# A change to a kernel

A Trainium2 kernel in raw Bass. Each change is traced through the code before it is run; then its result is given, and at the end why.

## The inputs

From the reference program:

~~~python
D_MODEL = 1024
BATCH = 1
SEQ = 2048
DEPTH = 1
CHUNK = 64
Q_BLOCK = 128
A_HEADS = 4
A_DH = D_MODEL // 16
B_HEADS = 8
B_DH = D_MODEL // 16
IDX_HEADS = 16
IDX_DH = 64
TOPK_MAX = 256
D_FF = 4 * D_MODEL
EPS = 1e-6
D_MIX = A_HEADS * 2 * A_DH + B_HEADS * B_DH
IN_SIZES = (A_HEADS * 2 * A_DH, A_HEADS * 2 * A_DH, A_HEADS * 2 * A_DH,
            B_HEADS * B_DH, B_DH, B_DH,
            IDX_HEADS * IDX_DH, IDX_DH, IDX_HEADS)
N_IN = sum(IN_SIZES)
kernel_name = "hybrid_diffattn_dsa_adaln_block"
_drawn_inputs = setup_inputs
def setup_inputs(seed: int = 0) -> dict:
    key = jax.random.key(seed)
    ks = jax.random.split(key, 16)
    nrm = jax.random.normal
    f32 = jnp.float32
    return {
        "x": nrm(ks[0], (BATCH, SEQ, D_MODEL), f32),
        "c": nrm(ks[1], (BATCH, D_MODEL), f32),
        "norm1_g": 1.0 + 0.02 * nrm(ks[2], (DEPTH, D_MODEL), f32),
        "norm2_g": 1.0 + 0.02 * nrm(ks[3], (DEPTH, D_MODEL), f32),
        "w_ada": nrm(ks[4], (DEPTH, D_MODEL, 6 * D_MODEL), f32) * D_MODEL ** -0.5,
        "b_ada": 0.02 * nrm(ks[5], (DEPTH, 6 * D_MODEL), f32),
        "w_in": nrm(ks[6], (DEPTH, D_MODEL, N_IN), f32) * D_MODEL ** -0.5,
        "lam_q1": 0.1 * nrm(ks[7], (DEPTH, A_DH), f32),
        "lam_k1": 0.1 * nrm(ks[8], (DEPTH, A_DH), f32),
        "lam_q2": 0.1 * nrm(ks[9], (DEPTH, A_DH), f32),
        "lam_k2": 0.1 * nrm(ks[10], (DEPTH, A_DH), f32),
        "subln_g": 1.0 + 0.02 * nrm(ks[11], (DEPTH, 2 * A_DH), f32),
        "w_out": nrm(ks[12], (DEPTH, D_MIX, D_MODEL), f32) * D_MIX ** -0.5,
        "w_ff1": nrm(ks[13], (DEPTH, D_MODEL, D_FF), f32) * D_MODEL ** -0.5,
        "w_ff2": nrm(ks[14], (DEPTH, D_FF, D_MODEL), f32) * D_FF ** -0.5,
        "final_g": 1.0 + 0.02 * nrm(ks[15], (D_MODEL,), f32),
    }
def setup_inputs(seed=0):
    import zlib
    import numpy as np
    out = dict(_drawn_inputs(seed))
    spreads = {}
    factors = {'norm2_g': 10.555,
     'lam_q1': 37.576,
     'lam_k1': 59.432,
     'lam_q2': 33.307,
     'lam_k2': 53.107,
     'subln_g': 7.725,
     'final_g': 7.947}
    for name, (base, spread) in spreads.items():
        noise = np.random.default_rng([zlib.crc32(name.encode()), seed]).standard_normal(out[name].shape)
        drawn = base * np.exp(spread * noise) if base else spread * noise
        out[name] = __import__('jax').numpy.asarray(drawn.astype(out[name].dtype))
    for name, factor in factors.items():
        out[name] = (out[name] * factor).astype(out[name].dtype)
    return out
~~~

## The kernel

This version passes the check below. Parts that the changes do not touch are left out, as marked.

~~~python
import math
from contextlib import ExitStack
import concourse.bass as bass
from concourse import mybir
F32 = mybir.dt.float32
F32R = mybir.dt.float32r
I32 = mybir.dt.int32
U8 = mybir.dt.uint8
I8 = mybir.dt.int8
ALU = mybir.AluOpType
ACT = mybir.ActivationFunctionType
AX = mybir.AxisListType
P = 128
SEQ = 2048
# ... lines 15 to 18 left out
GT = 512
NG = SEQ // GT
DH = 64
A_HEADS, B_HEADS, I_HEADS = 4, 8, 16
# ... lines 23 to 25 left out
R_AQ, R_AK, R_AV, R_BQ, R_BK, R_BV, R_IQ, R_IK, R_IW = 0, 512, 1024, 1536, 2048, 2112, 2176, 3200, 3264
# ... lines 27 to 33 left out
TOPK_ROUNDS = 24
# ... lines 35 to 46 left out
PLACES = dict(score=0.03, read=-3.29, exp=66.07, combine=-2.58, turn=-0.11, turned=-79.89, pv=0.26, out=-108.45,
              back=-88.77, backed=66.65, bias=38.40, search=-35.69, fetch=-21.49, keep=31.52, store=-45.68,
# ... lines 49 to 56 left out
class Scratch:
    def __init__(self, nc):
        def t(name, shape):
            return nc.dram_tensor("dram_" + name, shape, F32, kind="Internal").ap()
        self.proj = t("proj", [CT * P // DH, 2, DH, SEQ])
        self.by_part = self.proj.rearrange("(c m) r p t -> c (m r p) t", m=2)
# ... lines 63 to 71 left out
KEY_TILES = [*range(R_AK // P, R_AK // P + 4), R_BK // P, CT - 1]
def stores_of(tile):
    return 4 if tile in KEY_TILES else 1
def store_tile(eng, scr, tile, tok, hi, lo, both, s):
# ... lines 76 to 78 left out
    for part, src in enumerate((hi, lo)):
        for half in range(2):
            eng.dma_start(scr.proj[tile * P // DH + half, part, :, tok],
# ... lines 82 to 89 left out
class Rest:
    def __init__(self, raw, hi, lo):
        self.raw, self.hi, self.lo = raw, hi, lo
class Stored:
    def __init__(self, s_st, each, s_gate):
        self.s_st, self.each, self.s_gate = s_st, each, s_gate
    def wait(self, eng):
        for n, s in enumerate(self.s_st):
            eng.wait_ge(s, self.each(n))
        eng.wait_ge(self.s_gate, 16)
class Early:
    def __init__(self, nc, over):
        def sb(name, shape, dt=F32):
            return over.enter_context(nc.sbuf_tensor("early_" + name, shape, dt))
        self.va = sb("va", [P, NB, 512])
        self.vb = sb("vb", [P, NB, DH])
        self.kb = sb("kb", [P, SEQ], F32R)
        self.table = sb("table", [P, SEQ])
        self.second = sb("second", [P, SEQ])
        self.queries = sb("queries", [P, QU, 2, 2, 2, P], F32R)
        self.diagonal = sb("diagonal", [P, GT])
        self.low = sb("low", [P, GT])
        self.ka = sb("ka", [P, 2 * A_HEADS, SEQ], F32R)
# ... lines 113 to 118 stand in the diff
                     lam_q1, lam_k1, lam_q2, lam_k2):
    EC = 6 * DM // GT
    FIRST_CHUNKS = (2, 3, 0, 1)
    CHUNKS = FIRST_CHUNKS + tuple(range(4, EC))
    KH = KT // 2
    B_SH1, B_SC1, B_G1, B_SH2, B_SC2, B_G2 = range(0, 6 * KT, KT)
    VEC, TURNED = 64, 256
    ada_view = w_ada[0].rearrange("(p k) e -> p k e", k=KT)
    w_view = w_in[0].rearrange("(k p) e -> p k e", p=P)
    x_view = x[0].rearrange("(g t p) d -> g p t d", p=P, t=GT // P)
    TG = GT // P
    EV = 2
    WS = 3
    PB = 3
    EARLY = 3
    ADA_FROM = EARLY * NG - 2
    NI = len(INDEX_TILES)
    def stored_by(n):
        return sum(16 * stores_of(INDEX_TILES[order[m][0]]) for m in range(n % EV, n, EV))
    order = [(i, g) for g in range(NG) for i in range(EARLY)]
    order += [(i, g) for i in range(EARLY, NI) for g in range(NG)]
    through = [1 + max(n for n, (i, _) in enumerate(order) if i == tile) for tile in range(NI)]
    with ExitStack() as ctx:
        def sb(name, shape, dt=F32):
            return ctx.enter_context(nc.sbuf_tensor(name, shape, dt))
        def sem(name):
            return ctx.enter_context(nc.semaphore(name))
# ... lines 146 to 226 left out
        with nc.Block(no_gpsimd_drain=True) as block:
# ... lines 228 to 289 left out
            def _(act):
# ... lines 291 to 321 left out
                def first_parts(g, ks):
                    for k in ks:
                        n = g * KT + k
                        if k % 2:
# ... lines 326 to 329 left out
                            nc.scalar.activation(u[:, 1, :], tps[:, k % 4, :], ACT.Identity, bias=keep.cols[:, 1, k:k + 1],
# ... lines 331 to 513 left out
            def _(pe):
                def unit(n, i, g):
# ... lines 516 to 549 left out
                    columns(at)
                turn(0, 0, (0,))
                columns(3)
                turn(0, 0, (1,))
                turn(0, 1)
                for n, (i, g) in enumerate(order):
                    if ada_after(n - 3) is not None:
                        columns(ada_after(n - 3))
                    if n == len(order) - 1:
                        pe.wait_ge(s_gc, 1)
                        nc.tensor.matmul(cps[:, TURNED:TURNED + P], gcol[:], keep.ident[:], start=True,
                                         stop=True).then_inc(s_gt, 1)
                    if i < EARLY:
                        if g == 0:
                            pe.wait_ge(s_wlo, i + 1)
                        unit(n, i, g)
                        part = i - 1 if g == 0 else i
                        if g + 1 < NG and part in (0, 1):
                            turn(g + 1, part)
                    else:
                        pe.wait_ge(s_wlo, i + 1)
                        unit(n, i, g)
    return Stored(s_st, lambda n: stored_by(len(order) - len(order) % EV + n), s_gate)
REST_TILES = list(range(INDEX_TILES[0]))
# ... lines 574 to 579 stand in the diff
    WINDOW, RISES, FALLS = 3.413, 0.87, 0.42
    def __init__(self, half, again):
        self.clock = dict(PE=0.0, ACT=0.0, DVE=0.0, Q=0.0)
        self.half, self.again, self.window, self.used, self.before = half, again, 0.0, 0.0, None
    def close_window(self):
        used = self.used / self.WINDOW
        self.half = used <= self.RISES if self.half else used < self.FALLS
        self.window += self.WINDOW
        self.used = 0.0
    def run(self, job, begin):
        cost = job.cost
        if job.engine == "PE":
            sparse_pv = job.kind == "pv" and job.group.sparse
            after_sparse_pv = self.before is not None and self.before.kind == "pv" and self.before.group.sparse
            if job.kind == "score":
                cost += self.again if self.before is not None and self.before.kind == "score" else 0.0
            elif sparse_pv and after_sparse_pv:
                self.clock["PE"] -= 0.1
                begin = max(begin - 0.1, self.clock["PE"])
            elif sparse_pv:
                begin += 0.09
            self.before = job
            while begin >= self.window + self.WINDOW:
                self.close_window()
# ... lines 604 to 613 left out
class Step:
    def __init__(self, kind, engine, cost, late, key, after=(), **fields):
        self.kind, self.engine, self.cost, self.late, self.key = kind, engine, cost, late, key
        self.after, self.begin, self.end, self.seen, self.of = list(after), None, None, None, None
        self.block, self.k, self.head, self.c = (fields.get(x) for x in ("block", "k", "head", "c"))
        self.width, self.unit, self.r, self.on_act = (fields.get(x) for x in ("width", "unit", "r", "on_act"))
# ... lines 620 to 622 left out
def indexing_streams():
# ... lines 624 to 630 left out
    last_of_unit, read, added = {}, [], []
    for k, b in enumerate(range(2, NB)):
# ... lines 633 to 635 left out
        for h in range(I_HEADS):
            for c in range(chunks):
                width = min(SCH, length - c * SCH)
                unit = k * (I_HEADS // 2) + h // 2
                more = dict(block=b, k=k, head=h, c=c, width=width, unit=unit, n=n, chunks=chunks)
                key = k + h / I_HEADS
                after = [(read[n - 2], 0.0)] if n >= 2 else []
                if unit not in last_of_unit and unit >= IQU:
                    after.append((last_of_unit[unit - IQU], 3.1))
                score = put("index", Step("score", "PE", max(0.165, 0.887 * width / 1000), 0.163, key, after, **more))
                last_of_unit[unit] = score
                relu = put("relu", Step("relu", "ACT", 0.048 + 0.836 * width / 1000, 0.12, key,
                                        [(score, 0.0)] + ([(added[n - 2], 0.0)] if n >= 2 else []), **more))
                once = 0.13 + 1.04 * width / 1000 if h else 0.1 + 0.55 * width / 1000
                add = put("add", Step("add", "DVE", once, 0.09, key,
                                      [(relu, 0.0)] + [(x, 0.0) for x in (freed[k - 3:k - 2] if k >= 3 else [])], **more))
# ... lines 652 to 658 left out
        more = dict(block=b, k=k)
        last = put(chain, Step("start", "DVE", 0.16 + 1.045 * size, 0.06, k + 1, [(add, 0.0)], n=n, **more))
        last = put(chain, Step("steps", "DVE", 0.85, 0.08, k + 1, [(last, 0.0)], **more))
        for r in range(TOPK_ROUNDS):
# ... lines 663 to 665 left out
            last = put(chain, Step("count", "ACT" if on_act else "DVE",
                                   (0.277 if on_act else 0.13) + (0.834 if on_act else 1.045) * size, 0.1 if on_act else 0.083,
                                   where, after, r=r, on_act=on_act, **more))
            lower = (r + 1) % 8 == 7
            last = put(chain, Step("judge", "DVE", 0.505 if lower else 0.314, 0.08, where, [(last, 0.0)], r=r, on_act=on_act,
                                   last=lower, **more))
        for part, cost in enumerate((0.47 + 1.045 * size, 0.19 + 1.045 * size, 0.19 + 2.085 * size,
                                     0.25 + 1.045 * size, 0.09 + 1.045 * size)):
            after = [(last, 0.0)] + ([(freed[k - 1], 0.0)] if part == 1 and k else [])
            last = put(chain, Step("mask", "DVE", cost, 0.08, k + 1 + ROUNDS + INDEX_MASK, after, part=part, **more))
        freed.append(last)
        masks.append(put("kept_mask", Step("kept_mask", "Q", 0.55, 3.0, k + 1 + ROUNDS, [(last, 0.0)], **more)))
# ... lines 678 to 716 left out
        after = [(loads[n // 4], 0.0), (copies[n - 4] if n >= 4 else ends[len(REST_TILES) * NG - 4 + n], 0.0)]
# ... lines 718 to 721 left out
def indexing_plan():
# ... lines 723 to 725 left out
    def ready(job):
        seen, t = engines.SEEN[job.engine], 0.0
        if job.kind == "score" and job.unit < IQU:
            t = FIRST_LOADS
        for other, more in job.after:
            if other.seen is None:
                return None
            t = max(t, other.seen + more + seen)
# ... lines 734 to 761 left out
def indexing(nc, keep, scr, w_in, ht_hi, ht_lo, rest, before, early):
    w_view = w_in[0].rearrange("(k p) e -> p k e", p=P)
    plan, streams = indexing_plan()
    early_units = [rows for rows, _, _ in attention_units(attention_plan()[0])][:EARLY_UNITS]
    units = []
    for job in streams["index"]:
        if job.unit == len(units):
            units.append([job.block, job.head, 0])
        units[job.unit][2] = job.n + 1
    evacs = streams["evac"]
    stores = [sum(1 if e.tile in FULL_TILES else stores_of(e.tile) for e in evacs[:n + 1] if e.n % 2 == n % 2) for n in range(len(evacs))]
    with ExitStack() as ctx:
        def sb(name, shape, dt=F32):
            return ctx.enter_context(nc.sbuf_tensor(name, shape, dt))
        def sem(name):
            return ctx.enter_context(nc.semaphore(name))
# ... lines 778 to 797 left out
        tk = sb("tk", [P, 2, 8])
        sps = ctx.enter_context(nc.psum_tensor("isps", [P, 2, SCH], F32))
        ps = ctx.enter_context(nc.psum_tensor("r_ps", [P, 4, GT], F32))
        s_k = sem("s_ki_in")
        s_iwt = sem("s_iw_in")
        s_iwp = sem("s_iw_turned")
        s_iw = sem("s_iw")
        s_q = [sem(f"s_q_in{n}") for n in range(IQU)]
        s_qk = sem("s_scores")
        s_relu = sem("s_relu2")
        s_acc = sem("s_index_summed")
        s_thr = [sem(f"s_threshold{n}") for n in range(2)]
        s_cnt = [sem(f"s_counted{n}") for n in range(2)]
        s_mask = sem("s_masked")
        s_mst = [sem(f"s_mask_stored{n}") for n in range(2)]
        s_kept = [sem(f"s_rank_kept{n}") for n in range(3)]
        s_v = sem("s_dve_chain2")
        s_w = sem("s_rest_w_in")
        s_whi = sem("s_rest_w_hi")
        s_wlo = sem("s_rest_w_lo")
        s_mm = sem("s_rest_products")
        s_ehi = sem("s_rest_evac_hi")
        s_elo = sem("s_rest_evac_lo")
        s_st = [sem(f"s_rest_stored{n}") for n in range(2)]
        s_sc = sem("s_rest_scales")
        s_vin = [sem(f"s_values_in{n}") for n in range(5)]
        s_vt = sem("s_values_turned")
# ... lines 825 to 830 stand in the diff
        def sparse_rows(g):
            return early.ka[:, NG, g * GT:(g + 1) * GT] if g else early.ka[:, EARLY_KEYS - 1, GT:2 * GT]
        iw_rows = [ranks[n][0:I_HEADS, 0:SEQ - 2 * P] for n in (1, 2)]
        with nc.Block(no_gpsimd_drain=True) as block:
            @block.sync
            def _(sp):
                def load_unit(n):
                    b, head, _ = units[n]
                    if n >= IQU:
                        sp.wait_ge(s_qk, units[n - IQU][2])
                    row = R_IQ // DH + head
                    view = scr.by_part[row // 2, :, b * P:(b + 1) * P].rearrange("(x p) q -> p x q", p=DH)
                    for half in range(2):
                        sp.dma_start(iq[half * DH:(half + 1) * DH, n % IQU].rearrange("p r m q -> p (r m) q").bitcast(F32),
                                     view).then_inc(s_q[n % IQU], 16)
                before.wait(sp)
                load_unit(0)
                sp.dma_start(ki[:].bitcast(F32), scr.proj[R_IK // DH].rearrange("r p t -> (r p) t")).then_inc(s_k, 16)
                for part, dst in enumerate(iw_rows):
                    sp.dma_start(dst, scr.proj[R_IW // DH, part, 0:I_HEADS, 2 * P:SEQ]).then_inc(s_iwt, 16)
                for n in range(1, len(units)):
                    load_unit(n)
            @block.gpsimd
            def _(pool):
                def load_w(i):
                    tile = REST_TILES[i]
                    if i >= 2:
                        pool.wait_ge(s_wlo, i - 1)
                    pool.dma_start(w_raw[:], w_view[:, :, tile * P:(tile + 1) * P]).then_inc(s_w, 16)
                stored = [0, 0]
                kept = [0, 0, 0]
                def load_values(n):
                    if n == 0:
                        pool.wait_ge(s_mm, len(evacs))
                        for m in range(2):
                            pool.wait_ge(s_st[m], 16 * stored[m])
                    if n < NG:
                        pool.dma_start(early.ka[:, n, GT:].bitcast(F32).rearrange("p (c t) -> p c t", t=GT),
                                       scr.av[0:3 * P, n * GT:(n + 1) * GT].rearrange("(c p) t -> p c t", p=P)
                                       ).then_inc(s_vin[n], 16)
                    if n == 0:
                        pool.dma_start(early.low[:], scr.av[3 * P:, 0:GT]).then_inc(s_vin[0], 16)
                    elif n < NG:
                        tok = slice(n * GT, (n + 1) * GT)
                        pool.dma_start(early.kb[:, tok].bitcast(F32), scr.av[3 * P:, tok]).then_inc(s_vin[n], 16)
                    else:
                        for g in range(NG):
                            tok = slice(g * GT, (g + 1) * GT)
                            pool.dma_start(sparse_rows(g).bitcast(F32),
# ... lines 880 to 897 stand in the diff
                        pool.dma_start(early.rank[:, a:b], scr.ranks[0, :, a:b]).then_inc(s_rank_ahead, 16)
                def places():
                    nc.gpsimd.iota(early.second[:].bitcast(I32), pattern=[[1, SEQ]], base=P - SEQ - (P - 1),
                                   channel_multiplier=0).then_inc(s_place, 1)
                    nc.gpsimd.iota(early.diagonal[:, 0:P].bitcast(I32), pattern=[[-1, P]], base=-(P - 1),
                                   channel_multiplier=2).then_inc(s_place, 1)
                    pool.wait_ge(s_place, 2)
                    nc.gpsimd.tensor_copy(early.table[:], early.second[:].bitcast(I32)).then_inc(s_place, 1)
                    nc.gpsimd.tensor_copy(early.diagonal[:, P:2 * P],
                                          early.diagonal[:, 0:P].bitcast(I32)).then_inc(s_place, 1)
                for job in plan:
                    if job.kind == "store" and job.tile in FULL_TILES:
                        pool.wait_ge(s_ehi, job.n + 1)
                        row = (job.tile - FULL_TILES[0]) * P
                        pool.dma_start(scr.av[row:row + P, job.g * GT:(job.g + 1) * GT],
                                       ev_hi[:, job.n % 2, :].bitcast(F32)).then_inc(s_st[job.n % 2], 16)
                        stored[job.n % 2] += 1
                    elif job.kind == "store":
                        pool.wait_ge(s_elo, job.after[0][0].n_lo)
                        store_tile(pool, scr, job.tile, slice(job.g * GT, (job.g + 1) * GT), ev_hi[:, job.n % 2, :],
                                   ev_lo[:, job.n % 2, :], ev[:, job.n % 2], s_st[job.n % 2])
                        stored[job.n % 2] += stores_of(job.tile)
                    elif job.kind == "kept_mask":
                        pool.wait_ge(s_mask, job.k + 1)
                        length = P * (job.block + 1)
                        pool.dma_start(scr.masks[job.block, :, 0:length],
                                       below[:, job.k % 2, 0:length]).then_inc(s_mst[job.k % 2], 16)
                    elif job.kind == "keep":
                        pool.wait_ge(s_acc, job.n)
                        length = P * (job.block + 1)
                        pool.dma_start(scr.ranks[job.block - SPLIT, :, 0:length],
                                       ranks[job.k % 3][:, 0:length]).then_inc(s_kept[job.k % 3], 16)
                        kept[job.k % 3] += 1
                    elif job.kind == "weights":
                        load_w(job.n)
                    elif job.kind == "vload":
                        load_values(job.n)
                    elif job.kind == "ahead":
                        load_ahead()
                        places()
                for n in range(2):
                    pool.wait_ge(s_st[n], 16 * stored[n])
                    pool.wait_ge(s_mst[n], 16 * ((SPLIT - 2) // 2))
# ... lines 941 to 947 stand in the diff
            @block.tensor
            def _(pe):
                def turn_iw():
                    pe.wait_ge(s_iwt, 32)
                    for part in range(2):
                        for n in range(NB - 2):
                            at = part * GT + n * I_HEADS
                            tr = nc.tensor.transpose(sps[:, 1, at:at + I_HEADS], iw_rows[part][:, n * P:(n + 1) * P],
                                                     keep.ident[0:I_HEADS, 0:I_HEADS])
                    tr.then_inc(s_iwp, 1)
                seen = -1
                for job in plan:
                    if job.kind == "score":
                        if job.unit > seen:
                            if seen < 0:
                                turn_iw()
                                pe.wait_ge(s_k, 16)
                            seen = job.unit
                            pe.wait_ge(s_q[seen % IQU], 32 * (seen // IQU + 1))
                        if job.n == 1:
                            pe.wait_ge(s_iw, 2)
                        if job.n >= 2:
                            pe.wait_ge(s_relu, job.n - 1)
                        for a in range(0, job.width, GT):
                            b = min(a + GT, job.width)
                            for part in range(2):
                                mm = nc.tensor.matmul(sps[:, job.n % 2, a:b], iq[:, job.unit % IQU, part, job.head % 2, :],
# ... lines 975 to 994 left out
                    elif job.kind == "vturn":
# ... lines 996 to 1000 left out
                        if n < NB:
# ... lines 1002 to 1004 left out
                            for k in range(3):
                                nc.tensor.transpose(ps[:, n % 4, k * P:(k + 1) * P],
                                                    early.ka[:, g, (k + 1) * GT + t:(k + 1) * GT + t + P].bitcast(F32),
                                                    keep.ident[:])
                            last = early.low[:, t:t + P] if g == 0 else early.kb[:, n * P:(n + 1) * P].bitcast(F32)
# ... lines 1010 to 1021 left out
            def _(act):
# ... lines 1023 to 1026 left out
                for job in plan:
# ... lines 1028 to 1033 left out
                    elif job.kind == "count" and job.on_act:
# ... lines 1035 to 1038 left out
                        nc.scalar.activation(below[:, q, 0:length].bitcast(I8), ranks[job.k % 3][:, 0:length], ACT.Sign,
                                             bias=tk[:, q, TK_NT:TK_NT + 1],
                                             accum_out=tk[:, q, TK_N:TK_N + 1]).then_inc(s_cnt[q], 1)
                    elif job.kind == "vcopy":
                        act.wait_ge(s_vt, job.n + 1)
                        if job.n < NB:
                            to = early.va[:, job.n, :]
                        else:
                            to = early.vb[:, 8 * (job.n - NB):8 * (job.n - NB) + 8, :].rearrange("p n d -> p (n d)")
# ... lines 1048 to 1066 left out
            def _(dve):
# ... lines 1068 to 1086 left out
                while at < TOPK_ROUNDS:
                    more = min(at, TOPK_ROUNDS - at)
                    then(nc.vector.tensor_scalar(powers[:, at:at + more], powers[:, 0:more], 2.0 ** -at, None, ALU.mult))
                    at += more
# ... lines 1091 to 1099 left out
                for job in plan:
                    if job.kind in ("start", "steps", "count", "judge", "mask"):
                        length, q = P * (job.block + 1), job.k % 2
                        row = ranks[job.k % 3][:, 0:length]
                        def col(n, q=q):
                            return tk[:, q, n:n + 1]
# ... lines 1106 to 1190 left out
def output_mlp(nc, keep, scr, late, block, done, x, subln_g, w_out, w_ff1, w_ff2, final_g, out):
# ... lines 1192 to 1223 left out
    with ExitStack() as ctx:
        def sb(name, shape, dt=F32):
            return ctx.enter_context(nc.sbuf_tensor(name, shape, dt))
        def sem(name):
            return late.enter_context(nc.semaphore(name))
# ... lines 1229 to 1355 left out
        def steps(eng, step, weights=None, early=None, last=LAST):
# ... lines 1357 to 1363 left out
            for t in range(LOOP_END, last + 1):
                if early is not None:
                    early(t)
# ... lines 1367 to 1395 left out
        def _(sp):
# ... lines 1397 to 1457 left out
            def early(t):
# ... lines 1459 to 1469 left out
            steps(sp, step, early=early)
# ... lines 1471 to 1566 left out
        def _(act):
# ... lines 1568 to 1657 left out
            def early(t):
# ... lines 1659 to 1672 left out
            def last_tile():
# ... lines 1674 to 1676 left out
                for k in range(KT):
                    last = nc.scalar.activation(h2[:, slot, k, :], hps[:, k * P:(k + 1) * P], ACT.Identity,
                                                scale=keep.cols[:, 2, k:k + 1], bias=keep.cols[:, 3, k:k + 1])
# ... lines 1680 to 1713 left out
            steps(act, step, early=early)
# ... lines 1715 to 1780 left out
        def _(dve):
# ... lines 1782 to 1953 left out
            def early(t):
# ... lines 1955 to 2042 left out
            steps(dve, step, gates, early, NB)
# ... lines 2044 to 2098 left out
            def w2_sum(c):
# ... lines 2100 to 2104 left out
                if ii == 1:
                    w2_step(nc.vector.tensor_tensor(b, b, gate(0), ALU.mult))
                    w2_step(nc.vector.tensor_tensor(a, a, gate(1), ALU.mult))
                    last = nc.vector.tensor_tensor(a, a, b, ALU.subtract)
                elif ii in (2, 6):
                    w2_step(nc.vector.tensor_tensor(a, a, gate(1 if ii == 2 else 0), ALU.mult))
                    last = nc.vector.tensor_tensor(a, a, b, ALU.subtract)
                elif ii == 4:
                    w2_step(nc.vector.tensor_tensor(a, a, b, ALU.subtract))
                    last = nc.vector.tensor_tensor(a, a, gate(1), ALU.mult)
                else:
                    last = nc.vector.tensor_tensor(a, a, gate(1 if ii == 5 else 0), ALU.mult)
# ... lines 2117 to 2320 left out
class Job:
    def __init__(self, kind, engine, cost, late, key, group=None, after=(), **fields):
        self.kind, self.engine, self.cost, self.late, self.key, self.group = kind, engine, cost, late, key, group
        self.after = list(after)
# ... lines 2325 to 2328 left out
        self.width, self.last, self.unit = fields.get("width"), fields.get("last"), fields.get("unit")
        self.hm, self.n_head, self.length = fields.get("hm"), fields.get("n_head"), fields.get("length")
# ... lines 2331 to 2346 left out
def attention_streams():
    streams = dict(score=[], read=[], exp=[], combine=[], turn=[], turned=[], pv=[], out=[], back=[], backed=[],
                   bias=[], search=[], fetch=[], keep=[], store=[], chosen=[])
    hm = n_head = n_group = n_pv = n_slot = n_dense = 0
# ... lines 2351 to 2361 left out
    for i in range(SPLIT, NB):
        length, size, where = P * (i + 1), P * (i + 1) / 1000, SEARCHES[i]
        more = dict(block=i, length=length)
        last = add("fetch", Job("fetch", "Q", 0.6, 5.0, where, None, [last] if last else [], **more))
        last = add("search", Job("start", "DVE", 0.11 + 1.045 * size, 0.08, where, None, [last], **more))
        last = add("search", Job("steps", "DVE", 0.85, 0.08, where, None, [last], **more))
        for r in range(TOPK_ROUNDS):
            on_act = r % 8 != 7
            where = SEARCHES[i] + r * ROUND
            if on_act:
                last = Job("count", "ACT", 0.277 + 0.834 * size, 0.1, where, None, [last], r=r, on_act=True, **more)
            else:
                last = Job("count", "DVE", 0.115 + 1.055 * size, 0.083, where, None, [last], r=r, on_act=False, **more)
            add("search", last)
            lower = (r + 1) % 8 == 7
            last = add("search", Job("judge", "DVE", 0.505 if lower else 0.314, 0.08, where, None, [last], r=r,
                                     on_act=on_act, last=lower, **more))
        where = SEARCHES[i] + MASK_AT
        for part, cost in enumerate((0.47 + 1.045 * size, 0.19 + 1.045 * size, 0.07 + 2.11 * size,
                                     0.09 + 1.045 * size, 0.07 + 1.045 * size)):
            after = [last] + ([kept[i - 1]] if i > SPLIT and part == 0 else [])
            last = add("search", Job("mask", "DVE", cost, 0.08, where + part * MASK_STEP, None, after, part=part, **more))
        kept[i] = add("keep", Job("keep", "Q", 0.6, 3.2, where, None, [last], **more))
    for i in range(NB):
        length = P * (i + 1)
        size = length / 1000
        if i >= 2:
            more = dict(block=i, length=length)
            after = [reads[i - 1]]
            if i in kept:
                after.append(add("chosen", Job("chosen", "Q", 0.6, 3.5, 6 * i - 1.0, None, [kept[i], masks[i - 1]], **more)))
            masks[i] = add("bias", Job("bias", "DVE", 0.053 + 1.043 * size, 0.083, 6 * i - 1.0, None, after, **more))
        for g in range(6):
# ... lines 2395 to 2402 left out
            for hh in range(2):
                group.heads.append(n_head)
                for part, kind in enumerate(kinds):
# ... lines 2406 to 2408 left out
                    for c, chunks, width in chunked(i):
                        more = dict(what=kind, block=i, head=head, m=m, c=c, chunks=chunks, width=width, unit=units,
                                    hm=hm, n_head=n_head, last=c == chunks - 1, dense=n_dense)
                        score = add("score", Job("score", "PE", max(0.17, 0.896 * width / 1000), 0.163,
                                                 where - SCORES_AHEAD, group, [], **more))
# ... lines 2414 to 2423 left out
                        read = add("read", Job("read", "DVE", once + 0.19 * (kind == "map1" and c == chunks - 1) + 0.06 * (c > 0),
                                               0.083, where, group, after, score=score, **more))
                        read.freed = once + 0.085
                        score.of = read
                    exps.append(add("exp", Job("exp", "ACT", 0.277 + 0.834 * size, 0.1, where, group,
                                               [read] + ([groups[n - 4].stored] if n >= 4 else []), what=kind,
                                               head=head, hm=hm, n_head=n_head, length=length, dense=n_dense)))
                    hm += 1
                if not group.sparse:
                    combines.append(add("combine", Job("combine", "DVE", 0.63 + 1.04 * size, 0.08, where, group, exps[-2:],
                                                       head=n_head, hm=hm - 2, length=length, dense=n_dense)))
# ... lines 2435 to 2437 left out
            if group.sparse:
                group.sums = add("combine", Job("sums", "DVE", 0.073, 0.083, n + 1, group, exps, head=n_head - 2, hm=hm - 2))
# ... lines 2440 to 2474 left out
def attention_plan():
# ... lines 2476 to 2481 left out
    for job in streams["score"]:
        total[job.unit] = total.get(job.unit, 0) + 1
    def ready(job):
        seen, t = engines.SEEN[job.engine], 0.0
        after = job.after
        if job.kind == "score":
# ... lines 2488 to 2492 left out
            if job.unit not in unit_of:
# ... lines 2494 to 2511 left out
    while True:
# ... lines 2513 to 2529 left out
        if job.kind == "score":
            if job.unit not in unit_of:
                unit_of[job.unit] = len(unit_of)
                unit_left.append(total[job.unit])
                unit_end.append(0.0)
            job.n, job.n_unit = len(by_number), unit_of[job.unit]
# ... lines 2536 to 2545 left out
    read = pv = combines = inverted = marks = 0
    for job in plan:
# ... lines 2548 to 2562 left out
        elif job.kind == "exp":
            job.group.last_exp = job.hm + 1
# ... lines 2565 to 2585 left out
def attention(nc, keep, scr, late, block, early, spent):
    plan, by_number, freed = attention_plan()
    units = attention_units(plan)
    assert all(b == 0 for _, b, _ in units[:EARLY_UNITS])
    with ExitStack() as ctx:
        def sb(name, shape, dt=F32):
            return ctx.enter_context(nc.sbuf_tensor(name, shape, dt))
        def sem(name):
            return late.enter_context(nc.semaphore(name))
        va, vb, kb, table, second, queries, ka = early.va, early.vb, early.kb, early.table, early.second, early.queries, early.ka
        rank = early.rank
# ... lines 2597 to 2603 left out
        bias = sb("bias", [P, SEQ])
# ... lines 2605 to 2611 left out
        tk = sb("tk2", [P, 8])
        stat = sb("stat", [P, 8, 4])
        powers = sb("powers", [P, TOPK_ROUNDS])
        rinv = sb("rinv", [P, 8, 2])
        fac = sb("fac", [P, 1])
        sps = ctx.enter_context(nc.psum_tensor("sps", [P, 2, SCH], F32))
        tps = ctx.enter_context(nc.psum_tensor("tps2", [P, TR, GT], F32))
        ops = ctx.enter_context(nc.psum_tensor("ops2", [P, 2 * P], F32))
        s_k = [sem(f"s_k_in{n}") for n in range(NG)]
        s_q = [sem(f"s_q_in{n}") for n in range(QU)]
        s_qk = sem("s_scores")
        s_sf = sem("s_scores_read")
        s_negm = sem("s_maxima")
        s_exp = sem("s_exps")
        s_comb = sem("s_combined")
        s_t = sem("s_turned")
        s_te = sem("s_turned_out")
        s_pv = sem("s_pv")
        s_oe = sem("s_o_out")
        s_rinv = sem("s_sums_inverted")
        s_mst = [sem(f"s_mix_stored{n}") for n in range(2)]
        s_ch = sem("s_chosen_in")
        s_cl = sem("s_late_chosen_in")
# ... lines 2635 to 2640 stand in the diff
        s_cnt = sem("s_counted")
        s_mask = sem("s_masked")
        s_kept = [sem(f"s_mask_kept{n}") for n in range(2)]
        TK_NT, TK_N, TK_G, TK_R, TK_LO, TK_HI, TK_NEED, TK_T = range(8)
        def row_of(job):
            if job.what == "map2":
                return second_odd if job.dense % 2 else second
            return probs[:, job.n_head % 4, :]
        def mix_cols(group):
            if group.g in (2, 4):
                return slice(2 * P, 3 * P)
            return slice(0, P) if group.sparse else slice(0, 2 * P)
        def mix_free(eng, group):
            which, n = group.mix_slot()
            if n:
                eng.wait_ge(s_mst[which], 16 * n)
        @block.sync
        def _(sp):
            def load_unit(n):
                row, b, _ = units[n]
                if n >= QU:
                    sp.wait_ge(s_qk, units[n - QU][2])
                view = scr.by_part[row // P:row // P + 2, :, b * P:(b + 1) * P].rearrange("c (x p) q -> p (c x) q", p=DH)
                for half in range(2):
                    sp.dma_start(queries[half * DH:(half + 1) * DH, n % QU].rearrange("p c r m q -> p (c r m) q").bitcast(F32),
                                 view).then_inc(s_q[n % QU], 16)
            places = [(ka[:, hm], R_AK + hm * DH) for hm in range(2 * A_HEADS)]
            places += [(kb, R_BK)]
            def load_keys(dst, row, g):
                keys = slice(g * GT, (g + 1) * GT)
                sp.dma_start(dst[:, keys].bitcast(F32), scr.proj[row // DH, :, :, keys].rearrange("r p t -> (r p) t")
                             ).then_inc(s_k[g], 16)
            def load_chosen(b):
                if b >= 3:
                    sp.wait_ge(s_bias, b - 2)
                sp.dma_start(chosen[:, 0:P * (b + 1)], scr.masks[b, :, 0:P * (b + 1)]).then_inc(s_ch, 16)
            for dst, row in places[EARLY_KEYS:2 * A_HEADS]:
                load_keys(dst, row, 0)
            pieces = [(dst, row, g) for g in range(1, NG) for dst, row in places]
            for n in range(1, len(units)):
                if n >= EARLY_UNITS:
                    load_unit(n)
                if n == EARLY_UNITS:
                    load_chosen(2)
                if n <= len(pieces):
                    load_keys(*pieces[n - 1])
                b = units[n][1]
                if b >= 2 and (n + 1 == len(units) or units[n + 1][1] > b) and b + 1 < SPLIT:
# ... lines 2689 to 2694 stand in the diff
            pool.sem_clear(spent)
            nc.gpsimd.memset(bias[:, 0:1], 0.0).then_inc(s_free, 1)
            for job in plan:
                if job.kind == "fetch" and job.block > SPLIT:
                    pool.wait_ge(s_mask, job.block - SPLIT)
                    pool.dma_start(rank[:, 0:job.length],
                                   scr.ranks[job.block - SPLIT, :, 0:job.length]).then_inc(s_rank, 16)
                elif job.kind == "keep":
                    pool.wait_ge(s_mask, job.block - SPLIT + 1)
                    pool.dma_start(scr.masks[job.block, :, 0:job.length],
                                   below[:, 0:job.length]).then_inc(s_kept[job.block % 2], 16)
                elif job.kind == "chosen":
                    pool.wait_ge(s_bias, job.block - 2)
                    pool.wait_ge(s_kept[job.block % 2], 16 * ((job.block - SPLIT) // 2 + 1))
                    pool.dma_start(chosen[:, 0:job.length],
                                   scr.masks[job.block, :, 0:job.length]).then_inc(s_cl, 16)
                elif job.kind == "store":
                    g = job.group
                    if g.sparse:
                        pool.wait_ge(s_te, g.back + 1)
                        col, width = 512 + (g.g - 2) * 2 * DH, 2 * DH
                    else:
                        pool.wait_ge(s_oe, g.n + 1)
                        col, width = g.g * 2 * P, 2 * P
                    pool.dma_start(scr.mix[g.block * P:(g.block + 1) * P, col:col + width],
                                   mixst[:, mix_cols(g)]).then_inc(s_mst[g.mix_slot()[0]], 16)
        @block.tensor
        def _(pe):
            pe.wait_ge(s_id, 3)
            seen = -1
            groups = 1
            early_keys = True
            for job in plan:
                if job.kind == "score":
                    unit = job.n_unit
# ... lines 2730 to 2735 stand in the diff
                        early_keys = False
                        pe.wait_ge(s_k[0], 16 * (2 * A_HEADS - EARLY_KEYS))
                    if job.n >= 2:
                        before = by_number[job.n - 2]
                        pe.wait_ge(s_sf, before.read)
                    keys = kb if job.what == "sparse" else ka[:, 2 * job.head + (job.what == "map2"), :]
                    for a in range(0, job.width, GT):
                        b = min(a + GT, job.width)
                        if (job.c * SCH + a) // GT == groups:
                            pe.wait_ge(s_k[groups], 16 * (2 * A_HEADS + 1))
                            groups += 1
                        for n in range(2):
                            mm = nc.tensor.matmul(sps[:, job.n % 2, a:b], queries[:, unit % QU, job.m // 2, n, job.m % 2, :],
                                                  keys[:, job.c * SCH + a:job.c * SCH + b],
                                                  start=n == 0, stop=n == 1)
                    mm.then_inc(s_qk, 1)
                elif job.kind == "turn":
                    g = job.group
                    if job.first == 0:
                        if g.sparse:
                            pe.wait_ge(s_exp, g.last_exp)
                        else:
                            pe.wait_ge(s_comb, g.last_comb)
# ... lines 2759 to 2801 left out
        def _(act):
# ... lines 2803 to 2805 left out
            for job in plan:
                if job.kind == "exp":
# ... lines 2808 to 2812 left out
                    nc.scalar.activation(row, row, ACT.Exp, bias=stat[:, job.hm % 8, 2:3], scale=-1.0,
                                         accum_out=stat[:, job.hm % 8, 3:4]).then_inc(s_exp, 1)
                elif job.kind == "count" and job.on_act:
                    act.wait_ge(s_thr, job.marks)
                    nc.scalar.activation(tie[:, 0:job.length].bitcast(I8), rank[:, 0:job.length], ACT.Sign,
                                         bias=tk[:, TK_NT:TK_NT + 1],
                                         accum_out=tk[:, TK_N:TK_N + 1]).then_inc(s_cnt, 1)
# ... lines 2820 to 2852 left out
        def _(dve):
# ... lines 2854 to 2860 left out
            then(nc.vector.tensor_tensor(table[:, SEQ - P:SEQ], table[:, SEQ - P:SEQ], early.diagonal[:, P:2 * P],
# ... lines 2862 to 2864 left out
            def make_powers():
                then(nc.vector.memset(powers[:, 0:1], -1.0))
                at = 1
                while at < TOPK_ROUNDS:
                    more = min(at, TOPK_ROUNDS - at)
                    then(nc.vector.tensor_scalar(powers[:, at:at + more], powers[:, 0:more], 2.0 ** -at, None, ALU.mult))
                    at += more
            def col(n):
                return tk[:, n:n + 1]
            counted = searched = 0
            for job in plan:
# ... lines 2876 to 2940 left out
                elif job.kind == "bias":
# ... lines 2942 to 2949 left out
                    nc.vector.scalar_tensor_tensor(out=bias[:, 0:n], in0=chosen[:, 0:n], scalar=-BIG,
                                                   in1=table[:, SEQ - n:SEQ], op0=ALU.mult,
                                                   op1=ALU.min).then_inc(s_bias, 1)
                elif job.kind == "read":
# ... lines 2954 to 2962 left out
                    if job.what == "sparse" and job.block >= 2:
                        dve.wait_ge(s_bias, job.block - 1)
                        add = bias[:, job.c * SCH:job.c * SCH + job.width]
# ... lines 2966 to 2968 left out
                    st = stat[:, job.hm % 8, :]
# ... lines 2970 to 2978 left out
                elif job.kind == "combine":
                    dve.wait_ge(s_exp, job.hm + 2)
                    a, r = job.hm % 8, job.head % 8
# ... lines 2982 to 2991 left out
                elif job.kind == "sums":
                    dve.wait_ge(s_exp, job.hm + 2)
                    a, r = job.hm % 8, job.head % 8
# ... lines 2995 to 3009 left out
def hybrid_block(nc, x, c, norm1_g, norm2_g, w_ada, b_ada, w_in, lam_q1, lam_k1, lam_q2, lam_k2,
                 subln_g, w_out, w_ff1, w_ff2, final_g, out):
    scr = Scratch(nc)
    with ExitStack() as ctx:
        keep = Keep(nc, ctx)
        first = nc.free_semaphores[0]
        with ExitStack() as over:
            over.enter_context(nc.sbuf_tensor("first_high_group", [P, KT, GT], F32))
            w_early = over.enter_context(nc.sbuf_tensor("w_early", [P, 2, KT, P], F32))
            over.enter_context(nc.sbuf_tensor("before_last_group", [P, 2 * KT * GT - 2 * KT * P - 4 * DH], F32))
            lamt = over.enter_context(nc.sbuf_tensor("lamt", [P, 4, DH], F32))
            xt_first = over.enter_context(nc.sbuf_tensor("xt_first", [P, GT // P, DM], F32))
            over.enter_context(nc.sbuf_tensor("first_low_group", [P, KT, GT], F32))
            ada_first = over.enter_context(nc.sbuf_tensor("ada_first", [P, 3, KT, GT], F32))
        with ExitStack() as over:
            early = Early(nc, over)
        with ExitStack() as inner:
            ht_hi = inner.enter_context(nc.sbuf_tensor("ht_hi", [P, NG, KT, GT], F32R))
            ht_lo = inner.enter_context(nc.sbuf_tensor("ht_lo", [P, NG, KT, GT], F32R))
            with ExitStack() as over:
                rest = Rest(over.enter_context(nc.sbuf_tensor("r_w_raw", [P, KT, P], F32)),
                            over.enter_context(nc.sbuf_tensor("r_w_hi", [P, 2, KT, P], F32R)),
                            over.enter_context(nc.sbuf_tensor("r_w_lo", [P, 2, KT, P], F32R)))
            stored = index_projection(nc, keep, scr, x, w_in, ht_hi, ht_lo, xt_first, ada_first, lamt, w_early, rest,
                                      c, norm1_g, norm2_g, w_ada, b_ada, lam_q1, lam_k1, lam_q2, lam_k2)
            indexing(nc, keep, scr, w_in, ht_hi, ht_lo, rest, stored, early)
        spent = range(first, nc.free_semaphores[0])
        with ExitStack() as late, nc.Block(no_gpsimd_drain=True) as block:
            done = attention(nc, keep, scr, late, block, early, spent)
# ... lines 3039 to 3055 left out
~~~

## The check

Each version is built for the chip and then run in the instruction-level simulator with its race detector on. The run must end, and the outputs must be finite and agree with the reference within bounds. A version can fail by a data race, a semaphore race, a deadlock, NaN or inf, wrong values, a read of memory that it has not written, or a refusal by the build. The simulator fills memory that was never written with NaN and refuses most reads of bytes that still belong to an earlier tile.

## Change 1, to the kernel above

~~~diff
--- before.py
+++ after.py
@@ -113,6 +113,7 @@
         self.rank = sb("rank", [P, SEQ])
         self.rank_kept = None
         self.ranks_kept = 0
+        self.more_ahead, self.more = None, 0
         self.rank_ahead = None
         self.ranks_ahead = 0
 def index_projection(nc, keep, scr, x, w_in, ht_hi, ht_lo, xt_first, ada_first, lamt, w_early, rest, c, norm1_g, norm2_g, w_ada, b_ada,
@@ -574,6 +575,7 @@
 FULL_TILES = range(R_AV // P, R_AV // P + 4)
 IQU = 3
 EARLY_KEYS, EARLY_UNITS = 7, 3
+FIRST_KEYS = 4
 FIRST_LOADS = 10.0
 class Engines:
     SEEN = dict(PE=0.055, ACT=0.037, DVE=0.035, Q=0.1)
@@ -825,6 +827,7 @@
         s_vout = sem("s_values_out")
         s_idr = sem("s_ident_r")
         s_ahead = sem("s_keys_ahead")
+        s_more = sem("s_more_keys_ahead")
         s_rank_ahead = sem("s_rank_ahead")
         s_place = sem("s_places")
         TK_NT, TK_N, TK_G, TK_R, TK_LO, TK_HI, TK_NEED, TK_T = range(8)
@@ -880,18 +883,25 @@
                                            scr.proj[R_BV // DH, :, :, tok].rearrange("r p t -> (r p) t")
                                            ).then_inc(s_vin[NG], 16)
                 def load_ahead():
-                    for n in range(EARLY_UNITS):
+                    def load_queries(n, landed):
                         row = early_units[n] // P
                         view = scr.by_part[row:row + 2, :, 0:P].rearrange("c (x p) q -> p (c x) q", p=DH)
                         for half in range(2):
                             pool.dma_start(early.queries[half * DH:(half + 1) * DH, n].rearrange("p c r m q -> p (c r m) q")
-                                           .bitcast(F32), view).then_inc(s_ahead, 16)
-                    pool.dma_start(early.kb[:, 0:GT].bitcast(F32),
-                                   scr.proj[R_BK // DH, :, :, 0:GT].rearrange("r p t -> (r p) t")).then_inc(s_ahead, 16)
-                    for hm in range(EARLY_KEYS):
+                                           .bitcast(F32), view).then_inc(landed, 16)
+                    def load_keys(hm, landed):
                         pool.dma_start(early.ka[:, hm, 0:GT].bitcast(F32),
                                        scr.proj[R_AK // DH + hm, :, :, 0:GT].rearrange("r p t -> (r p) t")
-                                       ).then_inc(s_ahead, 16)
+                                       ).then_inc(landed, 16)
+                    load_queries(0, s_ahead)
+                    for hm in range(FIRST_KEYS):
+                        load_keys(hm, s_ahead)
+                    for n in range(1, EARLY_UNITS):
+                        load_queries(n, s_more)
+                    pool.dma_start(early.kb[:, 0:GT].bitcast(F32),
+                                   scr.proj[R_BK // DH, :, :, 0:GT].rearrange("r p t -> (r p) t")).then_inc(s_more, 16)
+                    for hm in range(FIRST_KEYS, EARLY_KEYS):
+                        load_keys(hm, s_more)
                     pool.wait_ge(s_kept[(SPLIT - 2) % 3], 16)
                     for a in range(0, P * (SPLIT + 1), GT):
                         b = min(a + GT, P * (SPLIT + 1))
@@ -941,7 +951,8 @@
                 for n in range(3):
                     if n != (NB - 3) % 3:
                         pool.wait_ge(s_kept[n], 16 * kept[n])
-                pool.wait_ge(s_ahead, 16 * (1 + EARLY_KEYS + 2 * EARLY_UNITS))
+                pool.wait_ge(s_ahead, 16 * (2 + FIRST_KEYS))
+                early.more_ahead, early.more = s_more, 1 + EARLY_KEYS - FIRST_KEYS + 2 * (EARLY_UNITS - 1)
                 early.rank_ahead, early.ranks_ahead = s_rank_ahead, (P * (SPLIT + 1) + GT - 1) // GT
                 pool.wait_ge(s_place, 4)
                 early.rank_kept, early.ranks_kept = s_kept[(NB - 3) % 3], kept[(NB - 3) % 3]
@@ -2635,6 +2646,7 @@
         s_bias = sem("s_biased")
         s_v = sem("s_dve_chain2")
         s_free = sem("s_rank_kept")
+        s_more = sem("s_more_keys")
         s_id = sem("s_stacked")
         s_rank = sem("s_rank_in")
         s_thr = sem("s_threshold")
@@ -2689,6 +2701,9 @@
                     load_chosen(b + 1)
         @block.gpsimd
         def _(pool):
+            pool.wait_ge(early.more_ahead, 16 * early.more)
+            nc.gpsimd.memset(bias[:, 0:1], 0.0).then_inc(s_more, 1)
+            pool.wait_ge(s_more, 1)
             pool.wait_ge(early.rank_ahead, 16 * early.ranks_ahead)
             pool.wait_ge(early.rank_kept, 16 * early.ranks_kept)
             pool.dma_reset(spent)
@@ -2730,6 +2745,8 @@
                     if unit > seen:
                         seen = unit
                         loads = unit // QU + (0 if unit % QU < EARLY_UNITS else 1)
+                        if unit == 1:
+                            pe.wait_ge(s_more, 1)
                         if loads:
                             pe.wait_ge(s_q[unit % QU], 32 * loads)
                     if early_keys and job.what != "sparse" and 2 * job.head + 1 >= EARLY_KEYS:
~~~

### Trace

1. The hunks, in order.
 - `Early` gains the fields `more_ahead` and `more`.
 - `FIRST_KEYS = 4` is new.
 - `indexing` gains a semaphore `s_more`.
 - `load_ahead` is reordered. Query unit 0 and `early.ka[:, 0..3, 0:GT]` count on `s_ahead`. Units 1 and 2, `early.kb[:, 0:GT]` and `ka` 4..6 count on `s_more`.
 - Pool's wait on `s_ahead` at the end of `indexing` becomes `16 * (2 + FIRST_KEYS)`, and the `s_more` count passes to attention.
 - `attention` gains its own `s_more`.
 - Pool in attention first waits for the old semaphore, writes `bias[:, 0:1]`, raises the new semaphore and waits for it.
 - PE waits for `s_more` at `unit == 1`.

2. Counts. `load_queries(0, s_ahead)` issues two DMAs, one per half, and the loop over `range(4)` issues four. That gives 6 * 16 = 96, and the wait is `16 * (2 + 4)` = 96. The second semaphore gets units 1 and 2 (4 DMAs), `kb` (1) and `hm` 4, 5, 6 (3), so 8 * 16 = 128. `early.more = 1 + 7 - 4 + 2 * 2` = 8, and the wait is 128. Both waits ask for the full total. The Trainium skill's DMA page says that only the full increment proves landing, and that intermediate values of a shared semaphore prove nothing. No intermediate value is used here.

3. Same transfers? Before, there were 6 query DMAs, 1 for `kb` and 7 for `ka`, 14 in all. Now there are 6 + 8 = 14. Destinations and sources are unchanged, and the queries of units 0..2 go to slots 0..2. No destination overlaps another, so the new issue order among them needs no wait. The gate that precedes the group is the same, and the rank load still follows on its own semaphore.

4. Does unit 0 use anything outside the first part? A unit holds `c` = 2 by `m` = 2 rows of 64, so four maps. A dense group stores `col, width = g.g * 2 * P, 2 * P`. Two dense groups therefore cover the first 512 columns, each with two heads (`for hh in range(2)`) of two maps. The key index is `2 * job.head + (job.what == "map2")`. Heads 0 and 1 give `ka` 0, 1, 2, 3, exactly the keys on `s_ahead`. Heads 2 and 3 give 4..7, where 7 is SP's load on `s_k[0]`. Sparse maps use `kb`. The numbering `unit_of[job.unit] = len(unit_of)` follows first appearance in the plan, and `early_units` comes from that same plan. The lines that fix each unit's row are left out; group order in the printed loop puts group 0 first.

5. Can PE miss the wait? `if unit > seen` fires at each first use. At unit 0, `seen` goes from -1 to 0 and `loads` = 0, with no wait on `s_more`. At unit 1 the wait comes before the first matmul of that unit. Unit 2 comes later on the same in-order stream. Unit 3 has slot 0 if `QU` is 3, and `load_unit` covers it after `s_qk` shows unit 0 done. The `early_keys` branch adds its own wait for `ka` 7. No read of `kb` or of `ka` 4..6 comes before the wait as long as unit 0 is the dense one of step 4.

6. Does the relay carry the landing? Pool waits for 128 on the old semaphore, and the `memset` then raises the new one on completion. PE's wait for 1 follows both. The waits on `rank_ahead` and `rank_kept` come after the relay, so they do not delay unit 1. Pool waits here only for DMAs already issued in the earlier block, so no cycle through PE is possible.

7. Is the old semaphore cleared safely? It was allocated inside `indexing`, so it should fall within `spent = range(first, nc.free_semaphores[0])`, as `rank_ahead` does. Its only wait stands on Pool before `dma_reset(spent)` and `sem_clear(spent)`, and all eight increments have arrived by then. The new semaphore is allocated by `late` after `spent` is formed, from ids starting at its end. A clear hitting a live counter is not shown by these lines. Two more semaphores against the 256 on the core, of which some are reserved, cannot be totalled from the printed lines.

8. Two writes of `bias[:, 0:1]` now stand on Pool. Could they race with each other? `pool.wait_ge(s_more, 1)` sits between the first memset and the rest, so the second is ordered. The later DVE write of `bias` was already behind the second memset or not, by lines left out; the first memset is earlier than the second and inherits that order. Pool may write a [128, 1] fp32 SBUF slice, so the operand is legal.

9. Could the first memset hit bytes still in use by the previous block? It now runs before `pool.wait_ge(early.rank_kept, ...)`. That wait covers the DMA that still reads `ranks[(NB - 3) % 3]`, which is `ranks[1]` for 16 blocks. If `bias` lies over that buffer in SBUF, the memset and the DMA read are unordered. The printed part shows `bias` allocated after some hidden tensors, while the `ranks` allocation is hidden too, so no address follows. Other DMAs of the earlier block (`s_st`, `s_mst`, the other two `s_kept`) are waited for at its end, and the eight loads target `early` buffers that attention keeps separate. The overlap stays possible but is not established.

10. Semaphore mix-up by name? Attention's local `s_more` is created by `sem("s_more_keys")`, a different name from `s_more_keys_ahead`, and the old one is reached only through `early.more_ahead`. The closures in `load_ahead` take the semaphore as `landed`, so nothing is rebound.

11. Forecast. Counts, slots and keys agree, and the relay orders unit 1 and later. The riskiest new data accesses are PE's reads of `kb` and `ka` 4..6, closed by `pe.wait_ge(s_more, 1)` at `unit == 1`. The remaining doubt is the early `bias` memset against the pending rank store. It would be a data race if the addresses overlap, and the printed lines do not show that. The version is expected to pass.

Verdict before the run: it passes the check (chance of passing: 66 in 100).

### Result

The version read memory that it had not written, or went out of bounds.

~~~text
RuntimeError: Attempt to read data for sbuf tensor rank1 (id: 56) accessed memory that's potentially conflicting with
  - bias (line 2603, 
~~~

## Trying a fix

Step 9 found it. In the message, `rank1` (id 56) is the buffer still being read and `bias` (line 2603, where the text is cut) the tensor overlying it. The relay must wait for `rank_kept` before its `memset` into `bias`; only that wait moves, while `rank_ahead` stays behind the relay.

~~~diff
--- before.py
+++ after.py
@@ -2703,8 +2703,8 @@
         def _(pool):
             pool.wait_ge(early.more_ahead, 16 * early.more)
+            pool.wait_ge(early.rank_kept, 16 * early.ranks_kept)
             nc.gpsimd.memset(bias[:, 0:1], 0.0).then_inc(s_more, 1)
             pool.wait_ge(s_more, 1)
             pool.wait_ge(early.rank_ahead, 16 * early.ranks_ahead)
-            pool.wait_ge(early.rank_kept, 16 * early.ranks_kept)
             pool.dma_reset(spent)
             pool.sem_clear(spent)
~~~

The last store from the rank buffer now lands before Pool first writes `bias`, as in the passing version. The moved wait concerns a DMA issued in the earlier block, so it closes no cycle, and no count or allocation changes. Both old semaphores are still waited for before the reset and clear. The remaining risk is a fault hidden behind this one, such as unit 0 reading a key outside the first four, because the lines that fix each unit's row are left out. Chance of passing: 84 in 100.

The patched version passed the check.

The passing run confirms that ordering the first write of `bias` after the `rank_kept` wait removes the conflict; the patched version was not run on a chip. The patch cures the fault. It gives up one overlap: PE's unit 1, through `s_more`, now also waits for the pending rank store, while unit 0 does not wait for `s_more`. The forecast's "Both old semaphores" is short by one: `more_ahead`, `rank_ahead` and `rank_kept` are all waited for before `pool.dma_reset(spent)`.

## Why change 1 failed

Bytes may not be written through a new tensor while a DMA still reads them through the old one. The message names the two tensors, `rank1` and `bias`; that the pending read is the last rank store follows from the waits in the code. The Trainium skill's DMA page adds that only the full completion count shows a transfer over. Before change 1, the only printed memset of `bias` followed the `rank_kept` wait. On a chip a zero could enter the stored ranks of block 15 if the store were still reading; not run.

The trace in hindsight. Step 9 reached the exact place but left the overlap "possible but is not established", and step 11 forecast a pass.

Addresses were not needed to lean the other way. The passing kernel writes `bias[:, 0:1]` only after the `rank_kept` wait and counts that write on `s_free = sem("s_rank_kept")`. A marker in `bias`, on a semaphore named after the kept rank, is strong evidence that `bias` takes over those bytes. The skipped wait under `n != (NB - 3) % 3` points the same way, since a store left pending across the blocks needs a gate before its bytes are reused.

Step 6 noted that the relay does not stand behind `rank_kept`; that is the exposure. Step 8 said the first memset "inherits that order". This holds towards later DVE writes of `bias`, but not towards the earlier DMA read, which the second memset follows through a wait that the first one lacks.

To carry over. When an instruction that only signals an event is added ahead of existing waits, check what its output buffer may overlay and which of those waits guarded that buffer's first write, above all where a DMA is left pending from the block before.
